# A change to a kernel

A Trainium2 kernel in raw Bass. Each change is traced through the code before it is run; then its result is given, and at the end why.

## The inputs

From the reference program:

~~~python
D_MODEL = 1024
BATCH = 1
SEQ = 1024
DEPTH = 1
PLE_DIM = 256
EXPAND = 2
D_MIX = EXPAND * D_MODEL
D_HGRN = D_MIX // 2
D_FOX = D_MIX - D_HGRN
HGRN_HEAD_DIM = 128
HGRN_HEADS = D_HGRN // HGRN_HEAD_DIM
FOX_HEAD_DIM = 64
FOX_HEADS = D_FOX // FOX_HEAD_DIM
HGRN_CHUNK = 32
FOX_BLOCK = 128
NORM_EPS = 1e-6
D_IN = 4 * D_HGRN + 4 * D_FOX + FOX_HEADS
SPLIT_POINTS = tuple(D_HGRN * j for j in range(1, 5)) + tuple(4 * D_HGRN + D_FOX * j for j in range(1, 5))
DEPTH_2 = 2
GRID_W = 64
CTX_LEN = 256
N_MIXERS = 2
HEAD_DIM = 64
N_HEADS = D_MODEL // HEAD_DIM
A_KV_HEADS = 4
A_GROUPS = N_HEADS // A_KV_HEADS
A_WINDOW = 128
A_BLOCK = 128
A_INNER = N_HEADS * HEAD_DIM
A_KV_DIM = A_KV_HEADS * HEAD_DIM
A_IN_DIM = 2 * A_INNER + 2 * A_KV_DIM
B_KH_MAX = 8
B_KW = 16
B_QW = 16
B_REG_W = 2 * B_KW
B_INNER = N_HEADS * HEAD_DIM
B_IN_DIM = 4 * B_INNER
ROPE_BASE = 10000.0
LN_EPS = 1e-5
NEG_INF = -1e30
DEEPNORM_ALPHA = (2.0 * DEPTH_2) ** 0.25
N_LAYERS_B = DEPTH_2 // 2
def setup_inputs(seed=0):
    out = dict(first_inputs(seed))
    for name, value in second_inputs(seed + 1).items():
        if name != "x":
            out[name + "_2"] = value
    return out
def setup_inputs(seed=0):
    import zlib
    import numpy as np
    out = dict(_drawn_inputs(seed))
    spreads = {}
    factors = {'b_ada_2': 8.0, 'a_sink_2': 45.56, 'b_rel_bias_2': 4.457, 'ctx_2': 2.828}
    for name, (base, spread) in spreads.items():
        noise = np.random.default_rng([zlib.crc32(name.encode()), seed]).standard_normal(out[name].shape)
        drawn = base * np.exp(spread * noise) if base else spread * noise
        out[name] = __import__('jax').numpy.asarray(drawn.astype(out[name].dtype))
    for name, factor in factors.items():
        out[name] = (out[name] * factor).astype(out[name].dtype)
    return out
~~~

## The kernel

This version passes the check below. Parts that the changes do not touch are left out, as marked.

~~~python
from contextlib import ExitStack
import numpy as np
import concourse.bass as bass
from concourse import mybir
F32 = mybir.dt.float32
F32R = mybir.dt.float32r
ALU = mybir.AluOpType
ACT = mybir.ActivationFunctionType
AX = mybir.AxisListType.X
ds = bass.ds
P = 128
T = 1024
D = 1024
C = 256
TC = T + C
KT = D // P
# ... lines 17 to 19 left out
PAIRS = 8
# ... lines 21 to 23 left out
GRID_W = 64
# ... lines 25 to 28 left out
ADA_UNITS = 48
V_NORM, V_GN, V_FINAL, V_LNG, V_LNB, V_BADA, V_LB, V_END = 0, 8, 16, 24, 40, 56, 104, 112
# ... lines 31 to 33 left out
U_FOX = U_FZ + 2
U_OUT = U_FOX + 4 * PAIRS
U_PLE = U_OUT + 2 * KT
U_GATE = U_PLE + 2
# ... lines 38 to 43 left out
def build_program(nc, a):
    ctx = ExitStack()
    def sb(name, shape, dt=F32, at=None):
        return (at or ctx).enter_context(nc.sbuf_tensor(name, shape, dt))
    def sem(name):
        return ctx.enter_context(nc.semaphore(name))
    with ctx:
        ps = ctx.enter_context(nc.psum_tensor("ps", [P, 8 * CH], F32))
        def bank(b, n=1):
            return ps[:, b * CH:(b + n) * CH]
        h_dram = nc.dram_tensor("residual", [KT, P, TC], F32).ap()
        y_dram = nc.dram_tensor("y_parts", [2, 17, P, TC], F32).ap()
        consts = sb("consts", [P, K_END])
        vecs = sb("vecs", [P, V_END])
        ident = consts[:, K_ID:K_ID + P]
        ada = sb("ada", [P, ADA_UNITS, 2])
        adv = sb("adv", [P, ADA_UNITS, 2])
        mod_g = sb("mod_g", [P, 2, KT, 2])
        mod_shift = sb("mod_shift", [P, 2, KT, 2])
        gates = sb("gates", [P, 2, KT, 3])
        ones_mean = sb("ones_mean", [P, P])
        small = sb("small", [P, 8])
# ... lines 66 to 76 left out
        w_used = sem("w_used")
# ... lines 78 to 109 left out
        def project(pe, n, slot, hi, lo, chunks, done, tiles=range(KT), first=0, start=True, stop=True, last=True,
                    ready=None, tiles_outer=False, late=None):
            pe.wait_ge(w_ready, n + 1)
            steps = [(c, i) for c in range(len(chunks)) for i in range(len(tiles))]
            if tiles_outer:
                steps.sort(key=lambda s: s[1])
            for c, i in steps:
                cols, out, waits = chunks[c]
                if i == 0:
                    for s, v in waits:
                        pe.wait_ge(s, v)
                if ready and (c == 0):
                    pe.wait_ge(*ready(i))
                if late and c == 1 and i == len(tiles) - 1:
                    pe.wait_ge(*late)
                for p, (w, u) in enumerate(((whi, hi), (whi, lo), (wlo, hi))):
                    mm = pe.matmul(out, w(slot, tiles[i]), u[:, first + i, cols],
                                   start=start and i == 0 and p == 0,
                                   stop=stop and i == len(tiles) - 1 and p == 2)
                if i == len(tiles) - 1:
                    mm.then_inc(w_used if last and c == len(chunks) - 1 else done, 1)
# ... lines 131 to 182 left out
        def norm1_dve(dve):
# ... lines 184 to 191 left out
            def low(k):
# ... lines 193 to 259 left out
        def hgrn_pe(pe):
# ... lines 261 to 266 left out
            with pe.Fori(0, HG) as h:
                n = h * 4 + U_HGRN
                def unit(j, b, waits):
                    project(pe, n + j, j % 2, u_hi, u_lo,
                            [(slice(c * CH, c * CH + CH), bank(b + c), waits if c == 0 else []) for c in range(2)],
                            h_chunk, ready=(lambda k: (u_ready, k + 1)) if j == 0 else None)
# ... lines 273 to 294 left out
                for lv in range(LEVELS):
                    pe.wait_ge(h_sc, h * 8 + max(lv - 2, 0 if lv < 2 else 1))
                    H = 1 << lv
# ... lines 298 to 376 left out
        def hgrn_dve(dve):
# ... lines 378 to 399 left out
            with dve.Fori(0, HG) as h:
# ... lines 401 to 425 left out
                for lv in range(LEVELS):
                    H = 1 << lv
# ... lines 428 to 437 left out
                for lv in range(LEVELS):
                    H = 1 << lv
# ... lines 440 to 447 left out
                for lv in range(LEVELS):
                    H = 1 << lv
# ... lines 450 to 464 left out
                for lv in range(LEVELS):
# ... lines 466 to 468 left out
                    H = 1 << lv
                    at = scores[:].rearrange("p j t -> p (j t)").rearrange("p (g r t) -> p g r t", r=2, t=H)[:, :, 1, :]
                    ins = dve.tensor_tensor(at, at, pairs[:, lv % 2, :].rearrange("p (g t) -> p g t", t=H), ALU.add)
                    if lv + 1 == LEVELS:
                        ins.then_inc(h_acc, 1)
                    add = ps[:, 6 * CH + lv * P:6 * CH + (lv + 1) * P]
# ... lines 475 to 488 left out
        class Attention:
# ... lines 490 to 516 left out
            def plan(self, ahead):
# ... lines 518 to 520 left out
                def add(group, eng, cost):
# ... lines 522 to 636 left out
            def copy_group(self, eng, it, g, copy):
# ... lines 638 to 644 left out
                if n < P:
                    ins = copy(self.pt[0:n, i % 3, full:full + P], src[0:n, full:full + P])
                if full:
                    ins = copy(self.pt[:, i % 3, 0:full], src[:, 0:full])
                ins.then_inc(self.copied[self.copier[g]], 1)
            def dve(self, dve, it, start, masks):
                start(self.nm[:, :, 0].rearrange("p (b h) -> p b h", h=2))
                dve.drain()
                for step in self.steps:
                    if step[0] == "S":
# ... lines 655 to 660 left out
                        for i, (p0, n, mask) in enumerate(segs):
# ... lines 662 to 664 left out
                            ins = dve.tensor_tensor_reduce(
# ... lines 666 to 689 left out
            def free(self, b):
# ... lines 691 to 707 left out
        class Flow:
# ... lines 709 to 794 left out
            def plan(self, before, turns, final, tables, last_fill):
# ... lines 796 to 826 left out
                ready = self.chunks[-1]["out"]
                for it, units in enumerate(turns):
# ... lines 829 to 946 left out
                    ready = self.chunks[-1]["out"]
            def free(self, b):
                return [[(self.shifted, self.count["S"]), (self.freed, self.count["G"]), (self.left, self.count["seg"]),
                         self.chunks[-1 if (self.chunks[-1]["seq"] - b) % 2 == 0 else -2]["out"]][b // 2]]
            def projections(self, pe, hi, lo, ready, before):
                for ch in self.chunks:
# ... lines 953 to 960 left out
                    for k in range(KT):
                        if ready and ch["seq"] == 0:
                            pe.wait_ge(*ready(k))
                        for p, (w, u) in enumerate(((whi, hi), (whi, lo), (wlo, hi))):
                            mm = pe.matmul(ps[:, b:b + ch["n"]], w(slot, k), u[:, k, ch["c0"]:ch["c0"] + ch["n"]],
                                           start=k == 0 and p == 0, stop=k == KT - 1 and p == 2)
                            if k == KT - 1 and p == 2:
                                mm.then_inc(w_used if ch["last"] else self.chunk, 1)
# ... lines 969 to 972 left out
            def pe(self, pe, steps, flow, before):
                for step in steps:
# ... lines 975 to 977 left out
                    elif step[0] == "S":
                        s = step[1]
                        pe.wait_ge(self.shifted, s["n"] - 1)
                        if s["head"]:
                            pe.wait_ge(*s["ready"])
# ... lines 983 to 1035 left out
            def act(self, act, steps, evacuate, load):
                for step in steps:
# ... lines 1038 to 1044 left out
                    elif step[0] == "T" and step[1]["kind"] != "N":
# ... lines 1046 to 1048 left out
                        if g["kind"] == "P":
                            w = P * len(g["items"])
                            nc.scalar.copy(self.pt_hi[:, g["high"] % 2, 0:w], ps[:, t:t + w]).then_inc(self.high, 1)
# ... lines 1052 to 1059 left out
                    elif step[0] == "M":
# ... lines 1061 to 1065 left out
                        nc.scalar.copy(self.o_other[HD:P, :], ps[0:HD, o + 2 * P:o + CH]).then_inc(self.moved, 1)
                    elif step[0] == "W":
                        act.drain()
                        nc.scalar.activation(self.silu[:], self.silu[:], ACT.Silu).then_inc(self.gated, 1)
                    elif step[0] == "Y":
# ... lines 1071 to 1073 left out
                        nc.scalar.copy(self.y_hi[:, cols], self.y[:, cols]).then_inc(self.hi_done, 1)
# ... lines 1075 to 1088 left out
            def dve(self, dve, steps, start, masks, evacuate, load):
                for step in steps:
                    if step[0] == "S":
# ... lines 1092 to 1098 left out
                        for i in range(len(rows[0])):
                            first, end = s["piece"] == 0 and i == 0, s["end"] and i == len(rows[0]) - 1
                            if not first:
                                dve.drain()
                            for hd in range(2):
# ... lines 1104 to 1107 left out
                                ins = dve.tensor_tensor_reduce(
# ... lines 1109 to 1111 left out
                        ins.then_inc(self.shifted, 1)
                    elif step[0] == "T":
                        g = step[1]
                        t = (self.t_bank + g["n"] % 2) * CH
                        if g["kind"] == "P":
                            dve.wait_ge(self.high, g["high"])
                            w, i = P * len(g["items"]), g["high"] % 2
                            dve.tensor_tensor(self.pt_lo[:, i, 0:w], ps[:, t:t + w], self.pt_hi[:, i, 0:w].bitcast(F32),
                                              ALU.subtract).then_inc(self.freed, 1)
                        elif g["kind"] == "VT":
                            dve.wait_ge(self.high, g["high"])
                            b0, n = g["chunk"]["c0"] // P, g["chunk"]["n"]
                            dve.tensor_tensor(self.v[:, b0:b0 + n // P, :, HD:P],
                                              ps[:, t:t + n].rearrange("p (j h d) -> p j h d", h=2, d=HD),
                                              self.v[:, b0:b0 + n // P, :, 0:HD].bitcast(F32),
                                              ALU.subtract).then_inc(self.freed, 1)
                        else:
# ... lines 1129 to 1131 left out
                            dve.tensor_tensor(y, y, ps[:, t:t + 2 * P], ALU.mult).then_inc(self.freed, 1)
# ... lines 1133 to 1140 left out
                    elif step[0] == "O":
# ... lines 1142 to 1147 left out
                        dve.tensor_tensor(y[HD:P], ps[HD:P, o + 2 * P:o + CH], self.o_other[HD:P, :],
                                          ALU.add).then_inc(self.left, 1)
                    elif step[0] == "E":
                        evacuate(dve, step[1])
                    elif step[0] == "Y":
# ... lines 1153 to 1156 left out
                        dve.tensor_tensor(y, y, self.silu[:, cols], ALU.mult).then_inc(self.gathered, 1)
                    elif step[0] == "D":
# ... lines 1159 to 1161 left out
                        dve.tensor_tensor(y, y, self.y_hi[:, cols].bitcast(F32),
                                          ALU.subtract).then_inc(self.lo_done, 1)
                    elif step[0] == "B":
# ... lines 1165 to 1167 left out
            def quiet(self):
                return [(self.spilled, 32 * (self.turns0 + PAIRS)),
                        (self.spilled_early, 32 * (self.early0 + len(self.early))), (self.summed, self.count["seg"])]
        ph3 = ctx.enter_context(ExitStack())
# ... lines 1172 to 1185 left out
        ph3.close()
        fb_loaded = sem("fb_loaded")
        fz_shift = sem("fz_shift")
        fz_act = sem("fz_act")
        fz_done = sem("fz_done")
        nf_stored = sem("nf_stored")
# ... lines 1192 to 1198 stand in the diff
        def fz_pe(pe):
            pe.wait_ge(h_sc, 8 * HG)
            project(pe, U_FZ, 0, u_hi, u_lo, [(slice(c * CH, c * CH + CH), bank(2 + c), []) for c in range(2)], h_chunk)
            pe.wait_ge(w_ready, U_FZ + 2)
            pe.drain().then_inc(w_used, 1)
        def fz_act_part(act):
# ... lines 1205 to 1207 left out
            act.wait_ge(w_used, U_FZ + 1)
            act.wait_ge(fb_loaded, 16)
            r = slice(0, 16)
# ... lines 1211 to 1220 left out
        def fz_dve(dve):
# ... lines 1222 to 1225 left out
            r = slice(0, 16)
            dve.scalar_tensor_tensor(nf_t[r], nf_t[r], 0.0, nf[r], ALU.min, ALU.subtract)
            dve.drain()
            dve.tensor_tensor_scan(nf[r], nf_b[r, 0, :], nf_t[r], 0.0, ALU.mult, ALU.subtract)
            dve.drain().then_inc(fz_done, 1)
        def fox_units(it, kinds):
            return [(kind, it, U_FOX + 4 * it + "QKVG".index(kind), [(0, CH), (CH, CH)]) for kind in kinds]
# ... lines 1233 to 1242 left out
        def fox_act(act):
            def evacuate(act, ch):
# ... lines 1245 to 1248 left out
                elif ch["kind"] == "K":
                    act.wait_ge(fox.scored, ch["scored"])
                    nc.scalar.copy(fox.k_hi[0][:, cols], src).then_inc(fox.high_out, 1)
                elif ch["kind"] == "V":
                    nc.scalar.copy(fox.vt[:, cols], src).then_inc(fox.act_out, 1)
                else:
                    nc.scalar.copy(fox.silu[:, cols], src).then_inc(fox.act_out, 1)
# ... lines 1256 to 1269 left out
        def fox_dve(dve):
            def evacuate(dve, ch):
                src, cols = fox.projected(ch), slice(ch["c0"], ch["c0"] + ch["n"])
                if ch["kind"] == "Q":
                    dve.wait_ge(fox.high_out, ch["out"][1])
                    dve.scalar_tensor_tensor(fox.q_lo[:, cols], src, HD ** -0.5, fox.q_hi[:, cols].bitcast(F32),
                                             ALU.mult, ALU.subtract).then_inc(fox.dve_out, 1)
                elif ch["kind"] == "K":
                    dve.wait_ge(fox.high_out, ch["out"][1])
                    dve.tensor_tensor(fox.k_lo[0][:, cols], src, fox.k_hi[0][:, cols].bitcast(F32),
                                      ALU.subtract).then_inc(fox.dve_out, 1)
            def load(dve, it, hd):
# ... lines 1282 to 1284 left out
                dve.tensor_tensor(nf_tri[:, hd, :].rearrange("p (b t) -> p b t", t=P),
                                  nf_b[:, hd, :].rearrange("p (b t) -> p b t", t=P),
                                  consts[:, K_TRI:K_TRI + P].unsqueeze(1).broadcast_to([P, 8, P]), ALU.add)
# ... lines 1288 to 1298 left out
                fox.dve(dve, steps, lambda it, hd: fox_top[:], masks, evacuate, load)
        block1.close()
        ph4 = ctx.enter_context(ExitStack())
        y_parts = [(sb(f"y_hi{i}", [P, KT, T], F32R, ph4), sb(f"y_lo{i}", [P, KT, T], F32R, ph4)) for i in range(2)]
        h_area = ctx.enter_context(ExitStack())
        h_sb = sb("h_sb", [P, KT, T], at=h_area)
# ... lines 1305 to 1330 stand in the diff
        ph4b.close()
        p_loaded = sem("p_loaded")
        p_hi_set = sem("p_hi_set")
        p_lo_set = sem("p_lo_set")
        h_hi_set = sem("h_hi_set")
        h_lo_set = sem("h_lo_set")
        ple_chunk = sem("ple_chunk")
        ple_done = sem("ple_done")
        g_chunk = sem("g_chunk")
        g_sig = sem("g_sig")
        g_added = sem("g_added")
        def two_chunks(b, waits):
            return [(slice(c * CH, c * CH + CH), bank(b + c), waits if c == 0 else []) for c in range(2)]
# ... lines 1344 to 1358 stand in the diff
                dve.tensor_tensor(mod_g[:, 0, :, 0], mod_g[:, 0, :, 0], vecs[:, V_FINAL:V_FINAL + KT], ALU.mult)
            else:
                dve.tensor_tensor(mod_shift[:, 1], mod_g[:, 1], ln_b, ALU.mult)
                dve.drain()
                dve.tensor_tensor(mod_shift[:, 1], mod_shift[:, 1], adv[:, 24:32, :], ALU.add)
                dve.tensor_tensor(mod_g[:, 1], mod_g[:, 1], vecs[:, V_LNG:V_LNG + KT].unsqueeze(2)
                                  .broadcast_to([P, KT, 2]), ALU.mult)
            dve.drain()
        def load_hgrn_parts(sp):
            sp.wait_ge(w_used, U_OUT)
# ... lines 1369 to 1373 left out
        def out1_pe(pe):
            with pe.Fori(0, 2) as i:
                for r in range(2):
                    pe.wait_ge(y4_loaded[r], 16 * 16)
                    for m in range(4):
                        free = [(o_added, i * (m + 1))] + fox.free(2 * m) + fox.free(2 * m + 1)
                        project(pe, i * 8 + (U_OUT + 4 * r + m), m % 2, *y_parts[r],
                                two_chunks(2 * m, [] if r else free), o_chunk, start=r == 0, stop=r == 1)
# ... lines 1382 to 1465 stand in the diff
                    act.wait_ge(w_used, i * 2 + (U_GATE + m + 1))
                    nc.scalar.activation(sig[:, 0, :], bank(2 * m, 2), ACT.Sigmoid).then_inc(g_sig, 1)
                    act.wait_ge(g_added, i * 2 + (m + 1))
                    act.wait_ge(n4_acc, i * 2 + m)
# ... lines 1470 to 1480 stand in the diff
            dve.memset(acc4[:], 0.0)
            with dve.Fori(0, KT // 2) as i:
                for m in range(2):
                    dve.wait_ge(g_sig, i * 2 + (m + 1))
                    row = lambda t: t[:, ds(i * 2 + m, 1), :].rearrange("p a t -> p (a t)")
                    dve.tensor_tensor(sig[:, 0, :], sig[:, 0, :], row(ple), ALU.mult)
                    dve.drain()
                    dve.tensor_tensor(row(h_sb), row(h_sb), sig[:, 0, :], ALU.add).then_inc(g_added, 1)
                    dve.wait_ge(n4_sq, i * 2 + (m + 1))
                    dve.tensor_tensor(acc4[:], acc4[:], sq4[:], ALU.add).then_inc(n4_acc, 1)
        ph4c = ctx.enter_context(ExitStack())
        diag4 = sb("diag4", [P, T], at=ph4c)
        ph4c.close()
# ... lines 1494 to 1498 left out
        ctx_loaded = sem("ctx_loaded")
        def norm4_act(act):
            act.wait_ge(n4_mean, 1)
            standard_deviations(act, T, 4, small[:, 1:2])
        def store_h3(act):
            for k in range(KT):
                act.wait_ge(n4_h, k + 1)
                act.dma_start(h_dram[k, :, 0:T], h_sb[:, k, :]).then_inc(h_stored, 16)
            act.wait_ge(ctx_loaded, 16)
            act.dma_start(h_dram[:, :, T:TC].rearrange("k p t -> p k t"), ctx_in[:]).then_inc(h_stored, 16)
# ... lines 1509 to 1515 left out
        def scale_h3(dve):
            for k in range(KT):
                dve.scalar_tensor_tensor(h_sb[:, k, :], h_sb[:, k, :], vecs[:, V_FINAL + k:V_FINAL + k + 1],
                                         bank(6, 2), ALU.mult, ALU.mult).then_inc(n4_h, 1)
        class Layer:
            def __init__(self, l, name, n_out, cols, first=None, by_parts=False):
                self.by_parts = by_parts
                self.l, self.name, self.n_out, self.cols, self.base = l, name, n_out, cols, l * KT
                self.chunks = [(0, CH), (CH, CH), (T, C)][:3 if cols == TC else 2]
                area = ctx.enter_context(ExitStack())
                self.yh = sb(f"{name}_out_yh", [P, KT, cols], F32R, area)
                self.yl = sb(f"{name}_out_yl", [P, KT, cols], F32R, area)
                self.acc = sb(f"{name}_acc", [P, cols], at=area)
# ... lines 1529 to 1535 stand in the diff
                area = ctx.enter_context(ExitStack())
                self.sq = sb(f"{name}_sq", [P, 2, cols], at=area)
                self.diag = sb(f"{name}_diag", [P, cols], at=area)
                area.close()
                for what in () if first else ("y_first", "y_early", "y_last", "res_loaded", "chunk", "gated", "added", "summed",
                                              "mean_sum", "centred", "sq_set", "sq_sum", "normed"):
                    self.sems[what] = sem(f"layer_{what}")
# ... lines 1543 to 1549 left out
            def span(self, b, waits=(), ctx_waits=()):
                return [(slice(t, t + n), ps[:, b * CH + t:b * CH + t + n],
                         {0: list(waits), T: list(ctx_waits)}.get(t, [])) for t, n in self.chunks]
            def flat(self, b):
                return ps[:, b * CH:b * CH + self.cols]
            def load_parts(self, sp, mixer):
                sp.wait_ge(w_used, self.n_out)
# ... lines 1557 to 1560 left out
                for k in range(KT - 1):
                    load(k, slice(0, self.cols), self.y_first)
                if self.by_parts:
                    sp.wait_ge(mixer.spilled_early, 32 * (mixer.early0 + len(mixer.early)))
                    for cols in mixer.early:
                        load(KT - 1, cols, self.y_early)
                sp.wait_ge(mixer.spilled, 32 * (mixer.turns0 + KT))
                load(KT - 1, mixer.late if self.by_parts else slice(0, self.cols), self.y_last)
            def pe(self, pe, mixer):
                last = (self.y_last, 32 * (self.l + 1))
                def ready(k):
                    return (self.y_first, 32 * (KT - 1) * (self.l + 1)) if k < KT - 1 else (
                        (self.y_early, 32 * len(mixer.early)) if self.by_parts else last)
                with pe.Fori(0, KT // 2) as i:
                    for m in range(2):
                        free = [w for b in (range(3) if m == 0 else range(3, 8)) for w in mixer.free(b)]
                        project(pe, i * 2 + (self.n_out + m), m, self.yh, self.yl,
                                self.span(3 * m, free + [(self.gated, i * 2 + (self.base + max(m - 1, 0)))]), self.chunk,
                                ready=ready, tiles_outer=m == 0 and not self.by_parts,
# ... lines 1580 to 1586 left out
                    pe.wait_ge(self.sq_set, self.base + k + 1)
                    token_means(pe, self.sq[:, k % 2, :], self.cols, 6, k).then_inc(self.sq_sum, 1)
                spread_rows(pe, self.cols, self.diag, 0, 3 + self.l)
            def act(self, act, mixer):
                for s, v in mixer.quiet():
                    act.wait_ge(s, v)
                def residual(i):
# ... lines 1594 to 1601 stand in the diff
                        act.wait_ge(self.sq_sum, self.base + k - 1)
                    nc.scalar.activation(self.sq[:, k % 2, :], self.h[:, k, :], ACT.Square).then_inc(self.sq_set, 1)
                act.wait_ge(self.sq_sum, self.base + KT)
                standard_deviations(act, self.cols, 6, small[:, 2:3])
# ... lines 1606 to 1614 stand in the diff
                                            gate[:, 0:1], gate[:, 2:3], ALU.mult, ALU.add)
                    if self.cols > T:
                        ins = dve.tensor_scalar(self.tmp[:, 0, T:], ps[:, 3 * m * CH + T:3 * m * CH + TC],
                                                gate[:, 1:2], None, ALU.mult)
                    ins.then_inc(self.gated, 1)
                    dve.drain()
                    dve.wait_ge(self.res_loaded, 32 * i + (16 * self.base + 32))
                    dve.scalar_tensor_tensor(self.h[:, k, :], self.res[:, m, :], ALPHA, self.tmp[:, 0, :],
                                             ALU.mult, ALU.add).then_inc(self.added, 1)
                    dve.drain()
                    dve.tensor_tensor(self.acc[:], self.acc[:], self.h[:, k, :], ALU.add).then_inc(self.summed, 1)
                dve.wait_ge(self.mean_sum, l + 1)
                for k in range(KT):
                    dve.tensor_tensor(self.h[:, k, :], self.h[:, k, :], self.flat(3), ALU.subtract
# ... lines 1629 to 1631 left out
            def scale(self, dve):
                for k in range(KT):
                    dve.scalar_tensor_tensor(self.h[:, k, 0:T], self.h[:, k, 0:T],
                                             vecs[:, V_LNG + 8 * self.l + k:V_LNG + 8 * self.l + k + 1],
                                             ps[:, 0:T], ALU.mult, ALU.mult).then_inc(self.normed, 1)
        class Modulated:
            def __init__(self, l, name, u, source, rows, first=None):
                self.l, self.u, self.source, self.rows = l, u, source, rows
                self.area = ctx.enter_context(ExitStack())
# ... lines 1641 to 1643 left out
                if first is None:
# ... lines 1645 to 1649 left out
            def ready(self, k):
# ... lines 1651 to 1662 left out
            def dve(self, dve, i):
                n = (T, C)[i]
                def low(k):
                    s = i * KT + k
                    dve.wait_ge(self.hi_set, self.base + s + 1)
                    dve.scalar_tensor_tensor(self.lo[:, k, self.part(i)], self.u[:, s % 2, 0:n],
                                             mod_shift[:, self.l, k, i:i + 1], self.hi[:, k, self.part(i)].bitcast(F32),
                                             ALU.add, ALU.subtract).then_inc(self.lo_set, 1)
                for k in range(KT):
# ... lines 1672 to 1674 left out
                    if rows is None:
                        ins = dve.tensor_scalar(u, self.source(k, i), g, None, ALU.mult)
                    else:
                        ins = dve.scalar_tensor_tensor(u, self.source(k, i), g, rows, ALU.mult, ALU.mult)
                    ins.then_inc(self.made, 1)
# ... lines 1680 to 1715 left out
        def wa_pe(pe):
            with pe.Fori(0, 2) as j:
                def unit(i, b, waits):
                    project(pe, j * 10 + (U_A + i), i % 2, mod_a.hi, mod_a.lo,
                            layer_a.span(b, waits, [mod_a.ctx_ready()]), wa.chunk, ready=mod_a.ready)
# ... lines 1721 to 1734 left out
        def load_tables(act):
            act.dma_start(rope[:], a["rope"]).then_inc(a_loaded, 16)
            act.dma_start(nsink[:], a["a_sink"].broadcast_to([P, 16])).then_inc(a_loaded, 16)
        def wa_act(act):
            with act.Fori(0, 2) as j:
                def copied(i, b, scale=1.0, to=wa.y[:]):
                    act.wait_ge(wa.chunk, j * 20 + 2 * (i + 1))
                    act.wait_ge(w_used, j * 10 + (U_A + i + 1))
# ... lines 1743 to 1749 left out
                nc.scalar.copy(wa_v[:], ps[:, 0:TC].rearrange("p (j t) -> p j t", t=P)).then_inc(a_vc, 1)
                act.wait_ge(a_turned, j * 5 + 1)
                for kk in range(2):
                    for half in range(2):
                        ins = nc.scalar.copy(wa_k2a[kk][rows_of(half), :], wa.y[rows_of(kk), :])
                ins.then_inc(a_hi, 1)
                act.wait_ge(a_lo, j * 5 + 1)
                for g in range(4):
# ... lines 1758 to 1760 left out
                    for hd in range(2):
                        ins = nc.scalar.copy(wa.q2[hd][rows_of(hd), :], wa.y[rows_of(hd), :])
                    ins.then_inc(a_hi, 1)
                    act.wait_ge(wa.chunk, j * 20 + 2 * (4 + 2 * g))
                    act.wait_ge(w_used, j * 10 + (U_A + 4 + 2 * g))
                    nc.scalar.activation(wa.silu[:], layer_a.flat(3), ACT.Silu).then_inc(a_g, 1)
                    wa.act(act, it)
                    wa.finish_act(act, it, it, TC)
        def wa_dve(dve):
# ... lines 1770 to 1772 left out
            with dve.Fori(0, 2) as j:
                def rotate(i, n, it):
# ... lines 1775 to 1783 left out
                    dve.tensor_tensor(wa.y[:, 0:T], wa.y[:, 0:T], wa_shuf, ALU.add).then_inc(a_turned, 1)
                rotate(1, j * 8, j * 4)
                dve.wait_ge(a_hi, j * 5 + 1)
                for kk in range(2):
                    r = rows_of(kk)
                    for half in range(2):
                        ins = dve.tensor_tensor(wa_k2b[kk][rows_of(half), :], wa.y[r, :],
                                                wa_k2a[kk][r, :].bitcast(F32), ALU.subtract)
                ins.then_inc(a_lo, 1)
                for g in range(4):
# ... lines 1794 to 1796 left out
                    for hd in range(2):
                        r = rows_of(hd)
                        ins = dve.tensor_tensor(wa.q2[hd][rows_of(1 - hd), :], wa.y[r, :],
                                                wa.q2[hd][r, :].bitcast(F32), ALU.subtract)
                    ins.then_inc(a_lo, 1)
# ... lines 1802 to 1855 left out
        def nb_act(act):
            def evacuate(act, ch):
# ... lines 1858 to 1861 left out
                elif ch["kind"] == "K":
                    act.wait_ge(nb.scored, ch["scored"])
                    nc.scalar.copy(nb.k_hi[0][:, cols], src).then_inc(nb.high_out, 1)
                elif ch["kind"] == "V":
                    nc.scalar.copy(nb.vt[:, cols], src).then_inc(nb.act_out, 1)
# ... lines 1867 to 2013 left out
def lay_out(x, p, norm_w, w_in, fox_fb, hgrn_gn, hgrn_lb_logits, w_out, w_ple, w_ple_gate, final_norm_w,
# ... lines 2015 to 2018 left out
    units = []
# ... lines 2020 to 2041 left out
    for lv in range(LEVELS):
        H = 1 << lv
# ... lines 2044 to 2056 left out
    first = np.clip(qc - 8, 0, GRID_W - 16)
# ... lines 2058 to 2073 left out
    vecs = np.concatenate([_tiles(norm_w[0]), _tiles(hgrn_gn[0]), _tiles(final_norm_w),
# ... lines 2075 to 2103 left out
~~~

## The check

Each version is built for the chip and then run in the instruction-level simulator with its race detector on. The run must end, and the outputs must be finite and agree with the reference within bounds. A version can fail by a data race, a semaphore race, a deadlock, NaN or inf, wrong values, a read of memory that it has not written, or a refusal by the build. The simulator fills memory that was never written with NaN and refuses most reads of bytes that still belong to an earlier tile.

## Change 1, to the kernel above

~~~diff
--- before.py
+++ after.py
@@ -1192,7 +1192,7 @@
         nf_loaded = sem("nf_loaded")
         cond_set = sem("cond_set")
         cond_loaded = sem("cond_loaded")
-        ada_loaded = [sem("ada_loaded0"), sem("ada_loaded1")]
+        ada_loaded = [sem(f"ada_loaded{i}") for i in range(4)]
         ada_done = sem("ada_done")
         area3 = sem("area3")
         nf_dram = nc.dram_tensor("nf_rows", [16, T], F32).ap()
@@ -1305,26 +1305,33 @@
         x_in = sb("x_in", [P, 2, T], at=h_area)
         ctx_in = sb("ctx_in", [P, KT, C], at=h_area)
         assert 2 * T == KT * C
-        p_in = ctx_in[:].rearrange("p k t -> p (k t)")
-        cond = h_sb[:, 4:6, :]
-        ada_pairs = [h_sb[:, 6:8, :], p_in.rearrange("p (u n) -> p u n", u=2)]
-        PAIRS_ADA = ADA_UNITS // 2
+        cond = ctx_in[:].rearrange("p k t -> p (k t)").rearrange("p (i n) -> p i n", i=2)
+        PAIRS_ADA = 20
         OUT1_ORDER = [("pair", p) for p in range(PAIRS_ADA)]
-        for k in range(4):
-            OUT1_ORDER.insert(10 + 3 * k, ("add", k))
-        OUT1_ORDER += [("add", k) for k in range(4, KT)]
+        for p, k in ((19, 7), (18, 6), (17, 5), (16, 4), (12, 3), (11, 2), (10, 1), (9, 0)):
+            OUT1_ORDER.insert(p, ("add", k))
+        OUT1_ORDER.insert(OUT1_ORDER.index(("add", 6)), ("low", 0))
         h_area.close()
         ph4.close()
         y4_loaded = [sem("y4_loaded_hgrn"), sem("y4_loaded_fox")]
         x4_loaded = sem("x4_loaded")
         o_chunk = sem("o_chunk")
         o_added = sem("o_added")
+        early = ctx.enter_context(ExitStack())
+        rows4 = sb("rows4", [P, 2 * KT, T], at=early)
+        early.close()
         ph4b = ctx.enter_context(ExitStack())
         r_hi = sb("r_hi", [P, KT, T], F32R, ph4b)
         r_lo = sb("r_lo", [P, KT, T], F32R, ph4b)
         ple = sb("ple", [P, KT, T], at=ph4b)
-        p_hi = sb("p_hi", [P, 2, T], F32R, ph4b)
-        p_lo = sb("p_lo", [P, 2, T], F32R, ph4b)
+        p_raw = rows4[:, KT - 2:KT, :]
+        p_hi = r_lo[:, KT - 4:KT - 2, :]
+        p_lo = r_lo[:, KT - 2:, :]
+        def ada_pair(p):
+            if p >= 16:
+                return rows4[:, KT + 2 * (p % 2):KT + 2 * (p % 2) + 2, :]
+            first = (4, 6, 0, 2)[p] if p < 4 else (4, 6)[p % 2]
+            return h_sb[:, first:first + 2, :]
         sig = sb("sig", [P, 1, T], at=ph4b)
         sq4 = sb("sq4", [P, T], at=ph4b)
         acc4 = sb("acc4", [P, T], at=ph4b)
@@ -1344,15 +1351,18 @@
         def modulation(dve, l):
             units = slice(24 * l, 24 * l + 24)
             ln_b = vecs[:, V_LNB:V_LNB + KT].unsqueeze(2).broadcast_to([P, KT, 2])
+            if l == 1:
+                units = slice(24, 40)
             dve.tensor_tensor(adv[:, units], ada[:, units], vecs[:, V_BADA:V_BADA + ADA_UNITS][:, units].unsqueeze(2)
-                              .broadcast_to([P, 24, 2]), ALU.add)
+                              .broadcast_to([P, units.stop - units.start, 2]), ALU.add)
             if l == 0:
                 dve.memset(gates[:, 0, :, 2], 0.0)
             else:
                 dve.tensor_scalar(gates[:, 1, :, 2], vecs[:, V_LNB:V_LNB + KT], ALPHA, None, ALU.mult)
             dve.drain()
             dve.tensor_scalar(mod_g[:, l], adv[:, 24 * l + 8:24 * l + 16, :], 1.0, None, ALU.add)
-            dve.tensor_copy(gates[:, l, :, 0:2], adv[:, 24 * l + 16:24 * l + 24, :])
+            if l == 0:
+                dve.tensor_copy(gates[:, 0, :, 0:2], adv[:, 16:24, :])
             dve.drain()
             if l == 0:
                 dve.tensor_copy(mod_shift[:, 0], adv[:, 0:8, :])
@@ -1382,84 +1392,93 @@
         def out1_act(act):
             for s, v in fox.quiet():
                 act.wait_ge(s, v)
+            for i in range(2):
+                act.dma_start(cond[:, i, :], a["cond"][i:i + 1, :].broadcast_to([P, D])).then_inc(cond_loaded, 16)
+            def load_pair(p):
+                if p >= 16:
+                    act.wait_ge(w_used, U_OUT + 12)
+                act.dma_start(ada_pair(p), a["w_ada"][2 * p:2 * p + 2].rearrange("u p n -> p u n")
+                              ).then_inc(ada_loaded[p % 4], 16)
+            def load_x(k):
+                act.dma_start(x_in[:, 0, :], a["x_t"][:, k, :]).then_inc(x4_loaded, 16)
+            for p in range(4):
+                load_pair(p)
+            act.wait_ge(cond_loaded, 32)
+            nc.scalar.activation(cond.rearrange("p a t -> p (a t)"), cond.rearrange("p a t -> p (a t)"),
+                                 ACT.Silu).then_inc(cond_set, 1)
             for k in range(KT):
                 for part in range(2):
                     act.dma_start(y_parts[1][part][:, k, :].bitcast(F32), y_dram[part, 1 + HG + k, :, 0:T]
                                   ).then_inc(y4_loaded[1], 16)
-            for i in range(2):
-                act.dma_start(cond[:, i, :], a["cond"][i:i + 1, :].broadcast_to([P, D])).then_inc(cond_loaded, 16)
-            def load_pair(p):
-                act.dma_start(ada_pairs[p % 2], a["w_ada"][2 * p:2 * p + 2].rearrange("u p n -> p u n")
-                              ).then_inc(ada_loaded[p % 2], 16)
-            def load_x(k):
-                act.dma_start(x_in[:, 0, :], a["x_t"][:, k, :]).then_inc(x4_loaded, 16)
-            load_pair(0)
-            load_pair(1)
             load_x(0)
-            act.wait_ge(cond_loaded, 32)
-            nc.scalar.activation(cond.rearrange("p a t -> p (a t)"), cond.rearrange("p a t -> p (a t)"),
-                                 ACT.Silu).then_inc(cond_set, 1)
             for what, n in OUT1_ORDER:
-                if what == "pair" and n + 2 < PAIRS_ADA:
-                    act.wait_ge(ada_done, n + 1)
-                    load_pair(n + 2)
-                elif what == "add" and n + 1 < KT:
-                    act.wait_ge(o_added, n + 1)
-                    load_x(n + 1)
-                elif what == "pair" and n == PAIRS_ADA - 1:
-                    act.wait_ge(ada_done, PAIRS_ADA)
-                    act.dma_start(p_in, a["p_t"].rearrange("p s t -> p (s t)")).then_inc(p_loaded, 16)
+                if what == "pair":
+                    nxt = {0: 4, 1: 5, 2: None, 3: None}.get(n, n + 2)
+                    if nxt and nxt < PAIRS_ADA:
+                        act.wait_ge(ada_done, n + 1)
+                        load_pair(nxt)
+                    if n == 15:
+                        act.dma_start(p_raw, a["p_t"]).then_inc(p_loaded, 16)
+                elif what == "add":
+                    if n + 1 < KT:
+                        act.wait_ge(o_added, n + 1)
+                        load_x(n + 1)
+                    if n == 4:
+                        act.wait_ge(p_loaded, 16)
+                        nc.scalar.copy(p_hi, p_raw).then_inc(p_hi_set, 1)
         def out1_dve(dve):
             dve.wait_ge(cond_set, 1)
             for what, n in OUT1_ORDER:
                 if what == "pair":
-                    dve.wait_ge(ada_loaded[n % 2], 16 * (n // 2 + 1))
+                    dve.wait_ge(ada_loaded[n % 4], 16 * (n // 4 + 1))
                     for j in range(2):
-                        w = ada_pairs[n % 2][:, j, :]
-                        for i, out in ((0, x_in[:, 1, :]), (1, w)):
-                            dve.drain()
+                        w = ada_pair(n)[:, j, :]
+                        for i, out in ((0, x_in[:, 1, :]), (1, w if n < 16 else x_in[:, 1, :])):
+                            if i == 0 or n >= 16:
+                                dve.drain()
                             ins = dve.tensor_tensor_reduce(out, w, cond[:, i, :], 1.0, small[:, 0:1], ALU.mult, ALU.add,
                                                            ada[:, 2 * n + j, i:i + 1])
                     ins.then_inc(ada_done, 1)
-                    if (n + 1) % 12 == 0:
+                    if n == 11:
                         dve.drain()
-                        modulation(dve, n // 12)
+                        modulation(dve, 0)
+                elif what == "low":
+                    dve.wait_ge(p_hi_set, 1)
+                    dve.tensor_tensor(p_lo, p_raw, p_hi.bitcast(F32), ALU.subtract).then_inc(p_lo_set, 1)
                 else:
                     i, m = n // 4, n % 4
                     dve.wait_ge(x4_loaded, 16 * (n + 1))
                     dve.wait_ge(o_chunk, 8 * i + 4 + m + 1)
                     dve.wait_ge(w_used, 8 * i + U_OUT + 4 + m + 1)
                     dve.tensor_tensor(h_sb[:, n, :], bank(2 * m, 2), x_in[:, 0, :], ALU.add).then_inc(o_added, 1)
+            dve.drain()
+            modulation(dve, 1)
         def ple_pe(pe):
             pe.wait_ge(p_lo_set, 1)
             for half in range(2):
                 for m in range(4):
                     j = 4 * half + m
-                    free = [(ple_done, j - 1)] if j >= 2 else [(o_added, KT)]
+                    free = [(ple_done, j - 1)] if j >= 2 else [(o_added, 5 + j)]
                     project(pe, U_PLE + half, half, p_hi, p_lo, two_chunks(2 * (m % 2), free), ple_chunk,
                             tiles=(2 * m, 2 * m + 1), last=m == 3)
         def gate_pe(pe):
-            pe.wait_ge(h_lo_set, KT)
             pe.wait_ge(ple_done, KT)
             with pe.Fori(0, KT // 2) as i:
                 for m in range(2):
                     free = [(g_sig, i * 2 + (m - 1))] if m else [(g_sig, i * 2)]
-                    project(pe, i * 2 + (U_GATE + m), m, r_hi, r_lo, two_chunks(2 * m, free), g_chunk)
+                    project(pe, i * 2 + (U_GATE + m), m, r_hi, r_lo, two_chunks(2 * m, free), g_chunk,
+                            ready=lambda k: (h_lo_set, k + 1))
         def ple_act(act):
             act.wait_ge(w_used, U_OUT + 12)
             for k in range(KT):
-                if k == KT - 1:
-                    act.wait_ge(o_added, KT)
-                    act.wait_ge(p_loaded, 16)
-                    nc.scalar.copy(p_hi[:].rearrange("p s t -> p (s t)"), p_in).then_inc(p_hi_set, 1)
                 act.wait_ge(o_added, k + 1)
                 nc.scalar.copy(r_hi[:, k, :], h_sb[:, k, :]).then_inc(h_hi_set, 1)
-            act.wait_ge(p_lo_set, 1)
-            act.dma_start(ctx_in[:], a["ctx_t"]).then_inc(ctx_loaded, 16)
             for m in range(KT):
                 act.wait_ge(ple_chunk, 2 * (m + 1) - (m + 1) // 4)
                 act.wait_ge(w_used, U_PLE + (m + 1) // 4)
                 nc.scalar.copy(ple[:, m, :], bank(2 * (m % 2), 2)).then_inc(ple_done, 1)
+            act.wait_ge(ada_done, PAIRS_ADA)
+            act.dma_start(ctx_in[:], a["ctx_t"]).then_inc(ctx_loaded, 16)
             with act.Fori(0, KT // 2) as i:
                 for m in range(2):
                     act.wait_ge(g_chunk, i * 2 + (m + 1))
@@ -1470,11 +1489,10 @@
                     nc.scalar.activation(sq4[:], h_sb[:, ds(i * 2 + m, 1), :].rearrange("p a t -> p (a t)"),
                                          ACT.Square).then_inc(n4_sq, 1)
         def ple_dve(dve):
-            dve.wait_ge(p_hi_set, 1)
-            dve.tensor_tensor(p_lo[:].rearrange("p s t -> p (s t)"), p_in,
-                              p_hi[:].bitcast(F32).rearrange("p s t -> p (s t)"), ALU.subtract).then_inc(p_lo_set, 1)
             for k in range(KT):
                 dve.wait_ge(h_hi_set, k + 1)
+                if k == KT - 4:
+                    dve.wait_ge(w_used, U_PLE + 2)
                 dve.tensor_tensor(r_lo[:, k, :], h_sb[:, k, :], r_hi[:, k, :].bitcast(F32),
                                   ALU.subtract).then_inc(h_lo_set, 1)
             dve.wait_ge(ple_done, KT)
@@ -1529,7 +1547,10 @@
                 self.res = sb(f"{name}_res", [P, 2, cols], at=area)
                 sb(f"{name}_gate", [P, 2, 3], at=area)
                 self.tmp = sb(f"{name}_tmp", [P, 1, cols], at=area)
-                sb(f"{name}_gap", [P, 26 * 256], at=area)
+                self.cond = sb(f"{name}_cond", [P, D], at=area)
+                self.ada_w = sb(f"{name}_ada_w", [P, 4, D], at=area)
+                self.ada_x = sb(f"{name}_ada_x", [P, D], at=area)
+                sb(f"{name}_gap", [P, 2 * 256], at=area)
                 self.u = sb(f"{name}_u", [P, 2, T], at=area)
                 self.h = sb(f"{name}_h", [P, KT, cols], at=area)
                 area.close()
@@ -1594,8 +1615,21 @@
                     for m in range(2):
                         act.wait_ge(self.added, i * 2 + self.base)
                         act.dma_start(self.res[:, m, :], h_dram[i * 2 + m, :, 0:self.cols]).then_inc(self.res_loaded, 16)
-                for i in range(KT // 2):
-                    residual(i)
+                def next_ada(i):
+                    act.wait_ge(ada_done, PAIRS_ADA + 2 * i)
+                    act.dma_start(self.ada_w[:], a["w_ada"][40 + 4 * i:44 + 4 * i].rearrange("u p n -> p u n")
+                                  ).then_inc(ada_loaded[i], 16)
+                residual(0)
+                if self.l == 0:
+                    act.dma_start(self.cond[:], a["cond"][0:1, :].broadcast_to([P, D])).then_inc(cond_loaded, 16)
+                    next_ada(0)
+                    act.wait_ge(cond_loaded, 48)
+                    nc.scalar.activation(self.cond[:], self.cond[:], ACT.Silu).then_inc(cond_set, 1)
+                residual(1)
+                if self.l == 0:
+                    next_ada(1)
+                residual(2)
+                residual(3)
                 for k in range(KT):
                     act.wait_ge(self.centred, self.base + k + 1)
                     if k >= 2:
@@ -1606,9 +1640,25 @@
             def dve(self, dve):
                 l = self.l
                 dve.memset(self.acc[:], 0.0)
+                def dot_gates(step):
+                    if step == 0:
+                        dve.wait_ge(cond_set, 2)
+                    dve.wait_ge(ada_loaded[step // 2], 16 * (PAIRS_ADA // 4 + 1))
+                    for j in range(2):
+                        w = self.ada_w[:, 2 * (step % 2) + j, :]
+                        dve.drain()
+                        ins = dve.tensor_tensor_reduce(self.ada_x[:], w, self.cond[:], 1.0, small[:, 0:1], ALU.mult,
+                                                       ALU.add, ada[:, 40 + 2 * step + j, 0:1])
+                    ins.then_inc(ada_done, 1)
+                    if step == 3:
+                        dve.drain()
+                        dve.tensor_tensor(gates[:, 1, :, 0], ada[:, 40:48, 0], vecs[:, V_BADA + 40:V_BADA + 48], ALU.add)
+                        dve.drain()
                 for k in range(KT):
                     i, m = k // 2, k % 2
                     gate = gates[:, l, k, :]
+                    if l == 0 and k in (2, 3, 5, 6):
+                        dot_gates((2, 3, 5, 6).index(k))
                     dve.wait_ge(self.chunk, (k + 1) * (len(self.chunks) - 1) + 2 * self.base)
                     dve.wait_ge(w_used, self.n_out + k + 1)
                     ins = dve.tensor_scalar(self.tmp[:, 0, 0:T], ps[:, 3 * m * CH:3 * m * CH + T],
~~~

### Trace

1. Hunks in order.
- `ada_loaded`: two semaphores become four.
- `cond` moves from `h_sb` rows 4-5 to `ctx_in`; `p_in` goes; `PAIRS_ADA` 24 → 20; new `OUT1_ORDER` with a "low" step.
- `rows4` [P,16,T] aliases `r_hi`+`r_lo`; `p_raw`, `p_hi`, `p_lo` become views there; `ada_pair(p)` is added; `sig`, `sq4`, `acc4` move down.
- `modulation(1)` covers units 24-39 and leaves out the gate copy.
- `out1_act`/`out1_dve` are reordered; a drain is dropped for i=1, n<16.
- `ple_pe`, `gate_pe`, `ple_act`, `ple_dve` get new waits.
- `Layer`: the gap is split into `cond`, `ada_w`, `ada_x`; ACT loads units 40-47 and DVE runs `dot_gates` (l=0).

2. The order. The inserts run from high index to low, each landing before its pair: p0..p8, add0, p9, add1, p10, add2, p11, add3, p12..p15, add4, p16, add5, p17, low, add6, p18, add7, p19. All 20 pairs and 8 adds are present.

3. Weight slots. Pairs 0-3 take `h_sb` rows 4-5, 6-7, 0-1, 2-3. ACT at n=0 waits `ada_done` 1 and loads pair 4 into rows 4-5; n=1 loads 5; n=2 and 3 load nothing; n=4 waits 5 and loads 6 into rows 4-5, just used by pair 4. n=13 waits 14 and loads 15 into rows 6-7. n=16 waits 17 and loads 18 over pair 16's rows. Each semaphore serves p%4: pair 4 waits 32 on the first, pair 19 waits 80 on the last, and no two loads of one semaphore are in flight together. Closed.

4. Can an add overwrite a pair still needed? add0 writes row 0 after pairs 2 and 3. add4 writes row 4 after pair 15; pair 14 was the last user of rows 4-5. Rows 6 and 7 were last used by pair 15, before add6 and add7. These are DVE accesses in queue order, and drains stand between the writes: pair 16's first drain follows pair 15's last in-place write. Closed.

5. The dropped drain. i=0 reads `w` and writes `x_in[:, 1, :]`; i=1 reads `w` and writes `w`. The two write different buffers and different `ada` columns, and i=1 reads nothing i=0 wrote. What remains is write-after-read on one engine. The Trainium skill's VectorE page makes that queue strict FIFO, with the next operation normally starting after the pipe empties; its warning concerns reading a previous operation's result. The next i=0 drains before it rewrites `x_in[:, 1, :]`. For n≥16 both write `x_in[:, 1, :]`, and both drain. `ins.then_inc(ada_done, 1)` sits on the last instruction of the FIFO. Closed for hardware; a detector strict about this hazard is a small residue.

6. Aliases of `y_parts[0]`. `ph4` is released, so `rows4` rows 0-7 are `y_hi0` and rows 8-15 are `y_lo0`. PE reads them for the last time in unit U_OUT+11 (i=1, r=0, m=3). `load_pair(16)`, at n=14, first runs `act.wait_ge(w_used, U_OUT + 12)`, the count after that unit. Pair 17, `p_t` and the copy to `p_hi` follow on ACT. DVE writes `p_lo` after `p_hi_set`. No overwrite is early.

7. Does that wait deadlock? PE's i=1, r=0 needs `o_added` up to 4. add0..add3 precede p12, and `load_x(1..4)` precede n=14 on ACT. add0 needs unit U_OUT+4, which needs `y4_loaded[1]` at 256; those 16 DMAs are issued before the loop, behind `fox.quiet()` and `cond_loaded`. ACT at n=14 waits for pair 14, already loaded at n=12. No cycle.

8. `p_raw` (r_hi rows 6-7), `p_hi` (r_lo rows 4-5), `p_lo` (rows 6-7). ACT copies `p_hi` at add4 after `p_loaded` 16; `p_t` was issued at n=15, before add4. DVE's "low" reads `p_raw` before add6. `ple_act` overwrites r_hi row 6 only after `o_added` 7, so after "low" in the same FIFO. `ple_dve` writes r_lo rows 0-3 after pairs 16-19 and a drain; at k=4 it waits `w_used` U_PLE+2, when both PLE units have finished reading `p_hi` and `p_lo`. Shapes are [P,2,T] throughout. `p_hi` and `p_lo` are written through F32R views before matmul reads them.

9. PLE banks. j=0 uses banks 0-1 after `o_added` 5 (add4 read them); j=1 uses 2-3 after 6 (add5); later j wait `ple_done` j-1. `p_lo_set` precedes add6 but depends on nothing in PLE. While DVE waits at k=4, ACT needs only `o_added` for its `r_hi` copies, then serves `ple_done`; PE advances. Closed.

10. `gate_pe`. Chunk 0 waits `h_lo_set` k+1 before tile k; by its last tile all eight are set, so chunk 1 needs none. The PLE banks are covered by `ple_done` KT. `sig`, `sq4`, `acc4` now sit on `y_lo1`, last read by unit U_OUT+15; ACT and DVE touch them after PLE matmuls behind it. Closed.

11. `ctx_in`. `cond` lives there until pair 19. `ple_act` waits `ada_done` 20 before loading `ctx_t`, whose reader waits `ctx_loaded`. The initial loads follow `fox.quiet()`.

12. Modulation. Pair 11 finishes unit 23 before `modulation(0)`; pair 19 finishes unit 39 before the trailing drain and `modulation(1)`, whose lines use `adv[:, 24:32]` and 32:40 only. Broadcast width is 16.

13. Layer loads. Space: 1024+4096+1024+512 = 6656 = 26·256, so `u` and `h` do not move. ACT: residual(0), `cond` to 48, units 40-43, Silu, residual(1) at `added` 2, then `ada_done` 22, units 44-47. DVE at k=2 waits `cond_set` 2 and 96 on `ada_loaded[0]` (five earlier loads, 80, plus 16). Steps 0 and 1 (k=2, 3) give 22, so `ada_w` is not overwritten early. k=3 needs residual(1), issued earlier. k=5 waits 96 on `ada_loaded[1]`. Steps 0-3 fill `ada` 40-47. No cycle.

14. Does layer 1 find every gate? `gates[:, 1, :, 0]` is written at k=6 of layer 0, column 2 by `modulation(1)`. Column 1 is no longer written, but is read only `if self.cols > T`. The line that gives layer 1's `cols` is left out; a final layer of T tokens reads no such column. Whether another tile lives in the old gap is also left out. ACT writes there only after `mixer.quiet()`, as with the adjacent `res`.

15. Weighing. No printed line yields a fault. The riskiest access is `p_raw` and the late pairs over `y_parts[0]`, closed by `act.wait_ge(w_used, U_OUT + 12)` and by "low" standing before add6. The residue is the undrained in-place write, the unseen gap tenants and layer 1's width. A pass is the forecast.

Verdict before the run: it passes the check (chance of passing: 77 in 100).

### Result

The version passed the check. It also gave the right result on a Trainium2 chip.

## Why change 1 passed

A near version failed with a data race:

~~~text
RaceCondition: Single-core race (core 0)
WRITE(rows4) without proper synchronization with prior op READ(y_lo1) which is PE instruction #6590, but this WRITE is only synchronized with PE instructions through #6570. The current op is SDMA packets on HWDGE queue of Activation (qActDynamicHW) engines 0,1,2,3,4,5,6,7,8,9,10,11,12,13,14,15 (#94 on engine 0).
Prior Instruction I-9103 :  PE Matmult out=[dt.float32@ps_set:[[4096, 128], [1, 512]]] in=[dt.float32r@y_lo1_set+6144:[[8192, 128], [1, 512]], dt.float32r@w_hi_set+768:[[2048, 128], [1, 128]]] start_tensor_calc=False stop_tensor_calc=False tile_size=(128, 128) tile_position=(0, 0) 
[cut]
~~~

From that version to this one:

~~~diff
--- before.py
+++ after.py
@@ -1318,11 +1318,11 @@
         o_chunk = sem("o_chunk")
         o_added = sem("o_added")
+        early = ctx.enter_context(ExitStack())
+        rows4 = sb("rows4", [P, 2 * KT, T], at=early)
+        early.close()
         ph4b = ctx.enter_context(ExitStack())
         r_hi = sb("r_hi", [P, KT, T], F32R, ph4b)
         r_lo = sb("r_lo", [P, KT, T], F32R, ph4b)
         ple = sb("ple", [P, KT, T], at=ph4b)
-        early = ctx.enter_context(ExitStack())
-        rows4 = sb("rows4", [P, 2 * KT, T], at=early)
-        early.close()
         p_raw = rows4[:, KT - 2:KT, :]
         p_hi = r_lo[:, KT - 4:KT - 2, :]
@@ -1478,4 +1478,5 @@
                 act.wait_ge(w_used, U_PLE + (m + 1) // 4)
                 nc.scalar.copy(ple[:, m, :], bank(2 * (m % 2), 2)).then_inc(ple_done, 1)
+            act.wait_ge(ada_done, PAIRS_ADA)
             act.dma_start(ctx_in[:], a["ctx_t"]).then_inc(ctx_loaded, 16)
             with act.Fori(0, KT // 2) as i:
~~~

The change lets ACT load late weight pairs and `p_t` into `rows4` while the out projection is still running. The place that could most easily break is where `rows4` lies. The passing version allocates it from `early` before `ph4b` opens, straight after `ph4.close()`, so its 16 rows of T share addresses with `r_hi` and `r_lo`, the room of `y_hi0` and `y_lo0`. Those parts are last read by the r=0 units of the second trip, U_OUT+8 to U_OUT+11, and `act.wait_ge(w_used, U_OUT + 12)` covers exactly these.

The near version allocated `rows4` after `ple`, hence past `r_hi`, `r_lo` and `ple`. The message shows a `rows4` write by a DMA on ACT's queue against a PE read of `y_lo1`. That is the r=1 part, read up to U_OUT+15, which the wait for U_OUT+12 does not cover; it names PE #6590 as unsynchronized, with the write ordered only through #6570. The read's offset of 6144 is row 6 of `y_lo1`, where `rows4` begins in that version, so the write is the `p_t` load into `p_raw`, rows 6-7 of `rows4`; pairs 16 to 19 write rows 8-11, which lie past `y_lo1`.

The near version also lacked `act.wait_ge(ada_done, PAIRS_ADA)` before the `ctx_t` load over `cond`. The message does not concern that line; its absence alone was not run.

The trace in hindsight. The forecast was right. Step 6 decided it: `rows4` rows 0-7 are `y_hi0`, rows 8-15 `y_lo0`, and the wait covers unit U_OUT+11; step 15 named that line. Step 11 also gives the guard on `ctx_in`. Recounted: 20 pairs and 8 adds, 96 on `ada_loaded[0]`, 6656 = 26·256. No step's conclusion is false, but step 5 names the wrong page for the strict FIFO: the TensorE and PSUM pages state it, not the VectorE page. Step 10's place for `sig`, `sq4`, `acc4` holds: r_hi, r_lo and ple fill 24 rows of T, so these follow in `y_lo1`. Step 14 rested on left-out lines, for layer 1's `cols` and the gap's tenants; step 5 left the undrained in-place write as a residue. The result settles these for this run: the simulator passed, and the chip gave the right result.

To carry over. When an early load is moved onto a released buffer, work out from the allocation order which old tensor lies under it, then check that the load's wait counts past that tensor's last reader and not merely past a neighbour's.
